# A change to a kernel

A Trainium2 kernel in raw Bass. Each change is traced through the code before it is run; then its result is given, and at the end why.

## The inputs

From the reference program:

~~~python
D_MODEL = 1024
BATCH = 1
SEQ = 256
DEPTH = 2
N_A = DEPTH // 2
N_B = DEPTH - N_A
LRU_WIDTH = D_MODEL
LRU_HEADS = 8
LRU_BLOCK = LRU_WIDTH // LRU_HEADS
LRU_CONV = 4
LRU_C = 8.0
N_HEADS = 8
HEAD_DIM = D_MODEL // N_HEADS
Q_BLOCK = 128
D_FF = 3 * D_MODEL
FFN_CONV = 3
DN_ALPHA = (2 * DEPTH) ** 0.25
DN_BETA = (8 * DEPTH) ** -0.25
LN_EPS = 1e-5
GRID_W = 64
CTX_LEN = 256
A_GROUPS = 4
A_GROUP_DIM = 128
A_WIDTH = A_GROUPS * A_GROUP_DIM
B_WIDTH = 512
CONV_WIDTH = 31
CONV_PAD = (CONV_WIDTH - 1) // 2
AB_IN = A_WIDTH + 2 * B_WIDTH
AB_MIX = A_WIDTH + B_WIDTH
C_HEADS = 4
C_KV_HEADS = 2
C_GROUP = C_HEADS // C_KV_HEADS
C_HEAD_DIM = 128
C_WIDTH = C_HEADS * C_HEAD_DIM
C_KV_WIDTH = C_KV_HEADS * C_HEAD_DIM
D_HEADS = 4
D_NOPE = 128
D_ROPE = 64
D_V = 128
Q_LORA = 384
KV_LORA = 256
D_WIDTH = D_HEADS * D_V
CD_IN = C_WIDTH + 2 * C_KV_WIDTH + Q_LORA + KV_LORA + D_ROPE
CD_MIX = C_WIDTH + D_WIDTH
ROPE_THETA = 10000.0
N_GROUPS = 4
EXPERTS_PER_GROUP = 8
TOP_K = 2
def setup_inputs(seed=0):
    out = dict(first_inputs(seed))
    for name, value in second_inputs(seed + 1).items():
        if name != "x":
            out[name + "_2"] = value
    return out
def setup_inputs(seed=0):
    import zlib
    import numpy as np
    out = dict(_drawn_inputs(seed))
    spreads = {}
    factors = {'lru_b_in': 3.617,
     'lru_conv_b': 4.266,
     'lru_b_gates': 8.0,
     'lru_b_out': 6.014,
     'ffn_conv_b': 6.565,
     'ctx_2': 3.014,
     'norm_mix_g_2': 3.889,
     'conv_b_2': 7.22,
     'conv_norm_g_2': 5.1,
     'q_norm_g_2': 8.0,
     'k_norm_g_2': 8.0,
     'cq_norm_g_2': 8.0,
     'ckv_norm_g_2': 8.0,
     'router_grp_b_2': 8.0,
     'router_exp_b_2': 5.64}
    for name, (base, spread) in spreads.items():
        noise = np.random.default_rng([zlib.crc32(name.encode()), seed]).standard_normal(out[name].shape)
        drawn = base * np.exp(spread * noise) if base else spread * noise
        out[name] = __import__('jax').numpy.asarray(drawn.astype(out[name].dtype))
    for name, factor in factors.items():
        out[name] = (out[name] * factor).astype(out[name].dtype)
    return out
~~~

## The kernel

This version passes the check below. Parts that the changes do not touch are left out, as marked.

~~~python
from contextlib import ExitStack
import numpy as np
import concourse.bass as bass
from concourse import mybir
ALU = mybir.AluOpType
ACT = mybir.ActivationFunctionType
AX = mybir.AxisListType
F32 = mybir.dt.float32
BF16 = mybir.dt.bfloat16
I32 = mybir.dt.int32
ds = bass.ds
P = 128
D = 1024
KT = D // P
S = 256
N2 = 2 * S
NH = 8
FF = 3 * D
CH = 512
NJ = FF // CH
MJ = CH // P
SLOTS = 6
MSLOTS = 6
ALPHA = (2 * 2) ** 0.25
LN_EPS = 1e-5
RMS_EPS = 1e-6
NE = 32
B = 64
NTOK = [2 * S, S]
NBLK = [2 * (((2 * n + NE * B) // B + 1) // 2) for n in NTOK]
CONV = 31
PADC = CONV // 2
GRID_W = 64
LN_MEAN, LN_STD, LN_VAR = 0, 2, 3
VEC = {}
_at = 0
for _name, _cols in [
    ("lru_b_in", 16), ("lru_conv_w", 4 * 8), ("lru_conv_b", 8), ("lru_b_gates", 16), ("lru_a", 8),
    ("lru_b_out", 8), ("ffn_conv_w", 2 * 3 * 48), ("ffn_conv_b", 2 * 48), ("ln_g", 4 * 8),
    ("ln_b", 4 * 8), ("c", 16), ("mod_b", 2 * 48), ("norm_mix_g", 16), ("norm_ffn_g", 16),
    ("conv_w", CONV * 4), ("conv_b", 4), ("conv_norm_g", 4), ("q_g", 1), ("k_g", 1), ("cq_g", 3),
    ("ckv_g", 2), ("final_g", 8),
]:
    VEC[_name] = _at
    _at += _cols
NVEC = _at
TAB = {}
_at = 0
for _name, _cols in [
    ("ident", 128), ("suffix", 128), ("before", 128), ("ones", 128), ("swap", 128), ("dft_d", 256),
    ("cos_l", 512), ("sin_l", 512), ("cos_c", 256), ("sin_c", 256), ("cos_d", 256), ("sin_d", 256),
    ("mask", 512), ("iota", 128), ("thresh", 8),
]:
    TAB[_name] = _at
    _at += _cols
NTAB = _at
def tables():
    t = np.zeros((P, NTAB), np.float32)
    p = np.arange(P)
    put = lambda name, a: t.__setitem__((slice(0, a.shape[0]), slice(TAB[name], TAB[name] + a.shape[1])), a)
    put("ident", np.eye(P))
    put("suffix", (p[:, None] >= p[None, :]).astype(np.float64))
    put("before", (p[:, None] < p[None, :]).astype(np.float64))
    put("ones", np.ones((P, P)))
    put("swap", (p[:, None] == (p[None, :] ^ 1)).astype(np.float64))
    ang = 2 * np.pi * np.outer(p, p) / P
    put("dft_d", np.concatenate([np.cos(ang), np.sin(ang)], 1) / np.sqrt(S * P))
    l = np.arange(S)
    ang = 2 * np.pi * (np.outer(l, l) % S) / S
    both = lambda a: a.reshape(2, P, S).transpose(1, 0, 2).reshape(P, 2 * S)
    put("cos_l", both(np.cos(ang)))
    put("sin_l", both(-np.sin(ang)))
    row, col = (l // GRID_W).astype(np.float32), (l % GRID_W).astype(np.float32)
    for name, dim in (("c", 128), ("d", 64)):
        nf = dim // 4
        inv = (np.float32(10000.0) ** (-np.arange(nf, dtype=np.float32) / np.float32(nf))).astype(np.float32)
        a = np.concatenate([inv[:, None] * row[None], inv[:, None] * col[None]], 0).astype(np.float64)
        cos, sin = np.repeat(np.cos(a), 2, 0), np.repeat(np.sin(a), 2, 0)
        sin[0::2] *= -1
        put("cos_" + name, cos)
        put("sin_" + name, sin)
    k = np.arange(S).reshape(2, P).T
    put("mask", (k[:, :, None] < l[None, None, :]).astype(np.float64).reshape(P, 2 * S))
    put("iota", np.tile(p, (P, 1)).astype(np.float64))
    put("thresh", np.tile(np.arange(8) * B, (P, 1)).astype(np.float64))
    return t
class Chain:
    def __init__(self, eng, sem):
        self.eng, self.sem, self.n, self.turn, self.per, self.start = eng, sem, 0, None, 0, 0
    def mark(self, ins):
        self.n += 1
        ins.then_inc(self.sem, 1)
        return self.n
    def wait(self, n):
        if self.turn is None:
            self.eng.wait_ge(self.sem, n)
        else:
            self.eng.wait_ge(self.sem, self.turn * self.per + n)
    def __call__(self, ins):
        self.wait(self.mark(ins))
    def loop(self, turn, per):
        self.turn, self.per, self.start = turn, per, self.n
    def end_loop(self, turns=None):
        assert self.n - self.start == self.per, (self.n - self.start, self.per)
        self.turn = None
        if turns is not None:
            self.n = self.start + self.per * turns
def build(nc, a):
    ctx = ExitStack()
    with ctx:
        def sb(name, shape, dt=F32):
            return ctx.enter_context(nc.sbuf_tensor(name, shape, dt))
        def sem(name):
            return ctx.enter_context(nc.semaphore(name))
        def sems(name, n):
            return [sem(f"{name}{i}") for i in range(n)]
        ring = sb("ring", [P, MSLOTS, KT * CH])
        X = sb("X", [P, KT, N2])
        H = sb("H", [P, KT, N2])
        S1 = sb("S1", [P, KT, N2])
        S2 = sb("S2", [P, KT, N2])
        S3 = sb("S3", [P, KT, N2])
        vec = sb("vec", [P, NVEC])
        tab = sb("tab", [P, NTAB])
        std = sb("std", [P, 2, N2])
        modv = sb("modv", [P, 2, 48, 2])
        gsv = sb("gsv", [P, 4, KT, 2])
        cs = sb("cs", [P, 16])
        sp = sb("sp", [P, 8, 8])
        rw = sb("rw", [P, 2, KT, 36])
        rb = sb("rb", [1, 2, 36])
        zb = sb("zb", [P, CH], BF16)
        rt = sb("rt", [P, 1024])
        dst = sb("dst", [P, 4, 2], I32)
        plan = sb("plan", [1, 2, 64], I32)
        T = ctx.enter_context(nc.psum_tensor("T", [P, 8, 512], F32))
        def tabv(name, n, off=0, rows=P):
            return tab[0:rows, TAB[name] + off:TAB[name] + off + n]
        def vc(name, i=0, n=1):
            return vec[:, VEC[name] + i:VEC[name] + i + n]
        ident, ones = tabv("ident", P), tabv("ones", P)
        def flat(t):
            return t[:, :, :].rearrange("p a n -> p (a n)")
        def part(t, off, *dims):
            n = int(np.prod(dims))
            v = flat(t)[:, off:off + n]
            if len(dims) == 2:
                return v.rearrange("p (a b) -> p a b", a=dims[0])
            if len(dims) == 3:
                return v.rearrange("p (a b c) -> p a b c", a=dims[0], b=dims[1])
            return v
        x1 = X[:, :, 0:S]
        y_rows = nc.dram_tensor("y_rows", (max(NBLK) * B, D), F32, kind="Internal").ap()
        def cols(w, n0, n):
            return w[:, n0:n0 + n].rearrange("(k p) n -> p k n", p=P)
        chunks, c0 = [], {}
        slot_of, nth, prev, _users = [], [], [], {}
        def add(name, sources, slots):
            c0[name] = len(chunks)
            for src, s_ in zip(sources, slots, strict=True):
                c = len(chunks)
                chunks.append(src)
                slot_of.append(s_)
                users = _users.setdefault(s_, [])
                prev.append(users[-1] if users else None)
                users.append(c)
                nth.append(len(users))
        def ffn_slots(a0, a1):
            return [x for j in range(NJ) for x in ((a0, a1)[j % 2], (a0, a1)[j % 2] + 1, 4, 4, 5)]
# ... lines 170 to 184 left out
        def slot(c, k=KT, n=CH):
            return ring[:, slot_of[c], 0:k * n].rearrange("p (k n) -> p k n", k=k)
        def mslot(s, k=KT, n=CH):
            return ring[:, s, 0:k * n].rearrange("p (k n) -> p k n", k=k)
# ... lines 189 to 199 left out
        def bank(u, n=2 * S):
            return T[:, u % 4, 0:n]
        def pair(u):
            return T[:, u % 4, :].rearrange("p (a n) -> p a n", a=2)
        def take(pe, u):
            if u >= 4:
                pe.wait_ge(free[u % 4], u // 4)
        def got(eng, u):
            eng.wait_ge(full[u % 4], u // 4 + 1)
        def read(eng, u):
            eng.wait_ge(free[u % 4], u // 4 + 1)
# ... lines 211 to 223 left out
        def pipelined(n, base):
            order = [("a", 0), ("a", 1)]
            for i in range(n):
                order.append(("b", i))
                if i >= 1:
                    order.append(("c", i - 1))
                if i + 2 < n:
                    order.append(("a", i + 2))
            order.append(("c", n - 1))
            return order, {key: base + j for j, key in enumerate(order)}
# ... lines 234 to 238 left out
        ln_src, ln_mean, ln_xc, ln_sq, ln_var = sem("ln_src"), sem("ln_mean"), sem("ln_xc"), sem("ln_sq"), sem("ln_var")
        ln_std, ln_nrm, x_ready = sem("ln_std"), sem("ln_nrm"), sem("x_ready")
        f_full, f_id, f_conv, f_gelu = sem("f_full"), sem("f_id"), sem("f_conv"), sem("f_gelu")
        g_ready, g_used = sem("g_ready"), sem("g_used")
        mod_acc_ready, mod_sum, mod_out = sem("mod_acc_ready"), sem("mod_sum"), sem("mod_out")
        mod_row, mod_turned = sem("mod_row"), sem("mod_turned")
        at_ln, at_l, at_e, at_w0, at_w = sem("at_ln"), sem("at_l"), sem("at_e"), sem("at_w0"), sem("at_w")
        gs_ready = sem("gs_ready")
        n_sq, n_ms, n_std, n_nrm, h_ready = sem("n_sq"), sem("n_ms"), sem("n_std"), sem("n_nrm"), sem("h_ready")
        ln_rs, ln_bc, n_rs, n_bc = sem("ln_rs"), sem("ln_bc"), sem("n_rs"), sem("n_bc")
        yc_ready, yn_ready, yb_ready = sem("yc_ready"), sem("yn_ready"), sem("yb_ready")
        act_own, dve_own = sem("act_own"), sem("dve_own")
        s_out = sem("s_out")
        r = {k: sem(k) for k in (
            "ge", "gx", "m_ready", "dest", "planned", "zeroed", "m_full", "sg", "hm", "hT_full", "hT", "xT", "tr",
            "y_full", "m_act", "oh", "oh_own", "y_all", "cb")}
        for k, n in (("landed", MSLOTS), ("y_st", 2), ("cg", 4)):
            r[k] = sems(k, n)
        cd_sq, cd_qk, cd_n, cd_rot = sem("cd_sq"), sem("cd_qk"), sem("cd_n"), sem("cd_rot")
        so_m, so_n = sem("so_m"), sem("so_n")
        block = ctx.enter_context(nc.Block())
        N_CONST, N_LATE = 2, 5
        att_order, att_u = pipelined(NH, u0["att"])
        so_order, so_u = pipelined(16, u0["soft"])
        def first_turn(eng, l):
            return 1 + eng.value_load(plan[0:1, 0, 0:1], min_val=NE // 2 - 1, max_val=NBLK[0] // 2 - 1) if l else 0
        def final_turn(eng, l, t0):
            return t0 + eng.value_load(plan[0:1, l, 0:1], min_val=NE // 2 - 1, max_val=NBLK[l] // 2 - 1)
        def turn_of_layer(i, t0, l):
            return i if l == 0 else nc.s_assert_within(i - t0, 0, NBLK[l] // 2 - 1, skip_runtime_bounds_check_because=
                                                       "the loop runs from t0 over at most that many turns")
        ybr, xp, xbr, gi, gr, av = (part(S1, 0, 8, S), part(S1, 2048, 8, S), part(S2, 0, 8, S),
                                    part(S2, 2048, 8, S), part(S3, 0, 8, S), part(S3, 2048, 8, S))
# ... lines 272 to 278 left out
        U = part(S2, 0, 4, 2, S + 2 * PADC)
# ... lines 280 to 282 left out
        yb = part(S3, 1024, 2, 512)
# ... lines 284 to 291 left out
        def kt8(t, k, n=S):
            return t[:, k, 0:n]
        TT = [NTOK[l] // P for l in range(2)]
        nsq0 = [0, 4, 6, 10, 14, 18]
        ACT_F = ACT.Identity
        @block.sync
        def _(sp_):
# ... lines 299 to 312 left out
            def static(c):
                if prev[c] is not None:
                    released(prev[c])
                src = chunks[c]
                k, n = src.shape[1], src.shape[2]
                sp_.dma_start(slot(c, k, n), src).then_inc(w_landed[slot_of[c]], 16)
            def ffn(l):
# ... lines 320 to 323 left out
                down = down.rearrange("(f p) n -> p f n", p=P)
                def load(i, p, j, peeled=False):
                    src = (up[:, :, ds(i * (2 * CH) + p * CH, CH)], up[:, :, ds(i * (2 * CH) + (p * CH + FF), CH)],
                           mw[:, :, ds(i * (4 * CH) + 2 * p * CH, CH)], mw[:, :, ds(i * (4 * CH) + (2 * p + 1) * CH, CH)],
                           down[:, ds(i * (2 * MJ) + p * MJ, MJ), :])[j]
                    c = base + 5 * p + j
                    if peeled:
                        released(prev[c])
                    else:
                        released(prev[c + 10], i - 1)
                    sp_.dma_start(slot(c, src.shape[1], src.shape[2]), src).then_inc(w_landed[slot_of[c]], 16)
                def pair_of_turns(i, peeled=False):
                    load(i, 0, 0, peeled)
                    if not peeled:
                        load(i - 1, 1, 3)
                    for p, j in ((0, 1), (0, 2), (0, 4), (1, 0), (0, 3), (1, 1), (1, 2), (1, 4)):
                        load(i, p, j, peeled)
# ... lines 341 to 344 left out
            def moe(l):
                weights = (a["exp_w_gate"], a["exp_w_up"], a["exp_w_down"])
                def load(m, w):
                    if m % 3 == 2:
                        src, dst_ = w.rearrange("e (c p a) n -> p (e c) (a n)", c=2, p=P), mslot(m, 2, 2 * D)
                    else:
                        src, dst_ = w.rearrange("e (p k) n -> p (e k n)", p=P), ring[:, m, :]
                    sp_.dma_start(dst_, src).then_inc(r["landed"][m], 16)
                for m in (3, 4, 5, 2, 0, 1):
                    released(max(c for c in _users[m] if c < before_moe[l]))
                    load(m, weights[m % 3][l][m // 3:m // 3 + 1])
                sp_.wait_ge(r["planned"], l + 1)
                t0 = first_turn(sp_, l)
                tl = final_turn(sp_, l, t0)
                def expert_of(i, s):
                    at = turn_of_layer(i, t0, l)
                    return sp_.value_load(plan[0:1, l, ds(at * 2 + (1 + s), 1)], min_val=0, max_val=NE - 1)
                def gate_up(i, s, e):
                    sp_.wait_ge(r["m_full"], 2 * i + (s + 1))
                    for j in range(2):
                        load(3 * s + j, weights[j][l][ds(e, 1)])
                def down(i, s, e):
                    sp_.wait_ge(r["y_full"], 2 * i + (s + 1))
                    load(3 * s + 2, weights[2][l][ds(e, 1)])
                gate_up(t0 + 1, 0, expert_of(t0 + 1, 0))
                with sp_.Fori(t0 + 1, tl) as i:
                    a0, b0 = expert_of(i, 0), expert_of(i, 1)
                    gate_up(i, 1, b0)
                    down(i, 0, a0)
                    gate_up(i + 1, 0, expert_of(i + 1, 0))
                    down(i, 1, b0)
                a0, b0 = expert_of(tl, 0), expert_of(tl, 1)
                gate_up(tl, 1, b0)
                down(tl, 0, a0)
                down(tl, 1, b0)
                if l == 0:
                    sp_.wait_ge(r["y_full"], tl * 2 + 4)
                    for t in range(TT[0]):
                        sp_.wait_ge(r["cg"][t], 32)
            for c in range(0, c0["ffn0"]):
                static(c)
# ... lines 386 to 396 left out
        def _(pe):
            def landed(c):
                pe.wait_ge(w_landed[slot_of[c]], 16 * nth[c])
            def dense(c, n_tiles, rhs, u, width, k_tiles=KT, n=CH, m0=0, ready=None):
# ... lines 401 to 413 left out
            def quarter_sums(x, n, start, stop, bank_=7):
                for q in range(4):
                    ins = pe.matmul(T[32 * q:32 * q + 32, bank_, 0:n // 4], ones[:, 0:32], x[:, q * n // 4:(q + 1) * n // 4],
                                    start=start, stop=stop)
                return ins
            def spread(n, bank_=6):
                for q in range(4):
                    ins = pe.matmul(T[:, bank_, q * n // 4:(q + 1) * n // 4], ident[:, 32 * q:32 * q + 1].to_broadcast([P, P]),
                                    std[:, 1, 0:n // 4], start=True, stop=True)
                return ins
            def keep_busy(n, bank_=5):
                for _ in range(n):
                    pe.matmul(T[:, bank_, :], zb[:, 0:P], zb[:, :], start=True, stop=True)
# ... lines 427 to 451 left out
            def ffn(l):
                base = c0[f"ffn{l}"]
                with pe.Fori(0, NJ // 2) as i:
                    for p in range(2):
                        ca, cb, cd = (base + 5 * p + j for j in (0, 1, 4))
                        wa, wb, wd = slot(ca), slot(cb), slot(cd, MJ, D)
                        def up(m):
                            pe.wait_ge(f_conv, i * 8 + (4 * p + 24 * l + m + 1))
                            for h, w in ((0, wa), (1, wb)):
                                for k in range(KT):
                                    if p == 0 and m == 0 and h == 0:
                                        pe.wait_ge(x_ready, 16 * l + k + 1)
                                    ins = pe.matmul(T[:, m % 2, h * S:(h + 1) * S], w[:, k, m * P:(m + 1) * P],
                                                    x1[:, k, :], start=(k == 0), stop=(k == KT - 1))
                            ins.then_inc(f_full, 1)
                        def down(m):
                            pe.wait_ge(g_ready, i * 8 + (4 * p + 24 * l + m + 3))
                            for d in range(KT):
                                ins = pe.matmul(T[:, 4 + d // 2, (d % 2) * S:(d % 2 + 1) * S], wd[:, m, d * P:(d + 1) * P],
                                                gT[:, m % 2, :], start=False, stop=False, skip_group_check=True)
                            ins.then_inc(g_used, 1)
                        pe.wait_ge(w_landed[slot_of[ca]], i * 16 + 16 * nth[ca])
                        pe.wait_ge(w_landed[slot_of[cb]], i * 16 + 16 * nth[cb])
                        up(0)
                        up(1)
# ... lines 477 to 493 left out
            def norm_sums(r, k_tiles=KT, n=N2, sq=S1, off=0):
                for k in range(k_tiles):
                    if k % 2 == 0:
                        pe.wait_ge(n_sq, nsq0[r] + k // 2 + 1)
                    ins = quarter_sums(sq[:, off + k, 0:n], n, k == 0, k == k_tiles - 1)
                ins.then_inc(n_ms, 1)
            def norm_spread(r, n=N2):
                pe.wait_ge(n_rs, r + 1)
                spread(n).then_inc(n_bc, 1)
            def norm(r, k_tiles=KT, n=N2, sq=S1, off=0):
                norm_sums(r, k_tiles, n, sq, off)
                keep_busy(6)
                norm_spread(r, n)
                keep_busy(6)
# ... lines 508 to 545 left out
            def experts(l):
# ... lines 547 to 549 left out
                    pe.sem_inc(r["y_full"], 2)
                def turn_tokens(i):
                    pe.wait_ge(r["xT"], 2 * i + 1)
                    pe.wait_ge(r["oh"], i + 1)
                    for k in range(KT):
                        for t in range(TT[l]):
                            ins = pe.matmul(T[:, 6 + k // 4, (k % 4) * P:(k % 4 + 1) * P],
                                            hrow[:, t, k * P:(k + 1) * P], onehot[:, t, :],
                                            start=(t == 0), stop=(t == TT[l] - 1))
                    ins.then_inc(r["tr"], 1)
                def up(i, s):
                    pe.wait_ge(r["landed"][3 * s], 16 * i + 16)
                    pe.wait_ge(r["landed"][3 * s + 1], 16 * i + 16)
                    pe.wait_ge(r["xT"], 2 * i + (s + 2))
                    for k in range(KT):
                        for c in range(2):
                            ins = pe.matmul(T[c * B:(c + 1) * B, s, :].rearrange("p (g n) -> p g n", g=2),
                                            xgT[:, k, s * B:(s + 1) * B],
                                            ring[:, 3 * s:3 * s + 2, k * CH + c * 256:k * CH + (c + 1) * 256],
                                            start=(k == 0), stop=(k == KT - 1))
                    ins.then_inc(r["m_full"], 1)
                def turn_hidden(i, s):
                    pe.wait_ge(r["hm"], 2 * i + (s + 1))
                    for j in range(2):
                        ins = pe.transpose(T[:, 2, j * P:(j + 1) * P], hm[:, s, j * P:(j + 1) * P], ident)
                    ins.then_inc(r["hT_full"], 1)
                def down(i, s):
                    pe.wait_ge(r["landed"][3 * s + 2], 16 * i + 16)
                    pe.wait_ge(r["m_act"], 2 * i + (s + 1))
                    pe.wait_ge(r["hT"], 2 * i + (s + 1))
                    wd = mslot(3 * s + 2, MJ, D)
                    for f in range(MJ):
                        off = (f % 2) * P + (f // 2) * B
                        for n in range(2):
                            ins = pe.matmul(T[n * B:(n + 1) * B, 4 + s, :], hT[:, s, off:off + B],
                                            wd[:, f, n * 512:(n + 1) * 512], start=(f == 0), stop=(f == MJ - 1))
                    ins.then_inc(r["y_full"], 1)
                for j in range(1, 5):
                    if 2 * TT[l] >= j:
# ... lines 589 to 608 left out
            def combine(l):
                tt = TT[l]
                pe.wait_ge(r["cb"], 4 + 2 * l)
                per = 4 // tt
                for k in range(KT):
# ... lines 614 to 733 left out
            def out_ab(m, tiles):
                for k in tiles:
                    if k >= 4:
                        pe.wait_ge(yb_ready, k - 3)
                    rhs = S1[:, k, :] if k < 4 else S3[:, k - 4, :]
                    ins = pe.matmul(bank(u + m), slot(c + m // 4)[:, k, (m % 4) * P:(m % 4 + 1) * P], rhs,
                                    start=(k == 0), stop=(k == KT - 1))
                return ins
# ... lines 742 to 836 left out
            for j in range(3):
                take(pe, u + j)
                rhs = qk[:, j, :] if j < 2 else qk[:, 2:4, 0:S]
                out = bank(u + j) if j < 2 else pair(u + j)
                pe.matmul(out, tabv("swap", P), rhs, start=True, stop=True).then_inc(full[(u + j) % 4], 1)
            u = u0["rope_d"]
            read(pe, u0["uq"] + 3)
            for j in range(3):
                take(pe, u + j)
                rhs = part(S2, 2560 + 512 * j, 512)[0:64, :] if j < 2 else kr[0:64, 0:S]
                pe.matmul(bank(u + j, 512 if j < 2 else S)[0:64, :], tabv("swap", 64, rows=64), rhs,
                          start=True, stop=True).then_inc(full[(u + j) % 4], 1)
            keep_busy(28)
            pe.wait_ge(cd_rot, 2)
# ... lines 851 to 885 left out
        def _(act):
            own = Chain(act, act_own)
            A = nc.scalar.activation
            def layer_norm(i):
                for j in range(4):
                    act.wait_ge(ln_xc, 4 * i + j + 1)
                    A(lsq[:, 2 * j:2 * j + 2, :], lxc[:, 2 * j:2 * j + 2, :], ACT.Square).then_inc(ln_sq, 1)
                act.wait_ge(ln_var, i + 1)
                A(std[:, 0, 0:S // 4], T[:, LN_VAR, 0:S // 4], ACT.Sqrt, scale=1.0 / D, bias=LN_EPS).then_inc(ln_std, 1)
                for k in range(KT):
                    act.wait_ge(ln_nrm, 8 * i + k + 1)
                    A(x1[:, k, :], lns[:, k, :], ACT_F, bias=vc("ln_b", 8 * i + k)).then_inc(x_ready, 1)
            def ffn(l):
                with act.Fori(0, NJ // 2) as i:
                    for t, m in ((t, t % 4) for t in range(8)):
                        for h in range(2):
# ... lines 902 to 906 left out
                            A(hab[:, m % 2, h, :], T[:, m % 2, h * S:(h + 1) * S], ACT_F,
                              scale=vec[:, ds(i * 8 + (VEC["ffn_conv_w"] + cw), 1)],
                              bias=vec[:, ds(i * 8 + (VEC["ffn_conv_b"] + cb), 1)]).then_inc(f_id, 1)
                        act.wait_ge(f_conv, i * 8 + (24 * l + t + 3))
                        A(hab[:, m % 2, 0, :], hab[:, m % 2, 0, :], ACT.Gelu_apprx_tanh).then_inc(f_gelu, 1)
                        if m == 3:
                            act.wait_ge(mod_sum, i * 2 + (t // 4 + NJ * l + 1))
                            A(mrow, T[:, 2, :], ACT.Copy).then_inc(mod_row, 1)
            def norm(r, src, k_tiles=KT, n=N2, sq=S1, off=0, wait=None, shift=None):
                for j in range(k_tiles // 2):
                    if wait is not None:
                        wait(2 * j + 1)
                    A(sq[:, off + 2 * j:off + 2 * j + 2, 0:n], src[:, 2 * j:2 * j + 2, 0:n],
# ... lines 920 to 931 left out
            def evac(u, out, n=512, rows=P, in_=None, scale=1.0, func=ACT_F, bias=0.0):
                got(act, u)
                A(out, bank(u, n)[0:rows, :] if in_ is None else in_, func, scale=scale, bias=bias)\
                    .then_inc(free[u % 4], 1)
            def route(l):
                tt = TT[l]
                u = u0[f"lgT{l}"]
                evac(u, lgT[:, 0:tt * P], in_=bank(u, tt * P)[0:36, :])
                nc.scalar.preload_act_table(ACT.Exp)
                for j in range(2 * tt):
                    u = u0[f"rows{l}"] + j
                    evac(u, hrow[:, j // 2, :].rearrange("p (k q) -> p k q", k=KT)[:, :, (j % 2) * 64:(j % 2 + 1) * 64],
                         in_=bank(u).rearrange("p (q k) -> p k q", k=KT))
                act.wait_ge(r["ge"], l + 1)
                A(rt[:, 512:512 + 5 * tt], rt[:, 512:512 + 5 * tt], ACT.Exp).then_inc(r["gx"], 1)
            def experts(l):
                nc.scalar.preload_act_table(ACT.Silu)
                act.wait_ge(r["planned"], l + 1)
                t0 = first_turn(act, l)
                tl = final_turn(act, l, t0)
                if l == 0:
                    for s in range(2):
                        act.sem_inc(r["y_st"][s], 32)
                    act.sem_inc(r["m_act"], 2)
                act.wait_ge(r["zeroed"], 16 * 4)
                def gate(i, s):
                    act.wait_ge(r["m_full"], 2 * i + (s + 3))
                    A(sg[:, s, :], T[:, s, 0:256], ACT.Silu).then_inc(r["sg"], 1)
                def store(i, s):
                    at = turn_of_layer(i, t0, l)
                    act.wait_ge(r["y_st"][s], 32 * i + 32)
                    act.wait_ge(r["y_full"], 2 * i + (s + 3))
                    A(yb[:, s, :], T[:, 4 + s, :], ACT.Copy).then_inc(r["m_act"], 1)
                    act.wait_ge(r["m_act"], 2 * i + (s + 3))
                    for n in range(2):
                        act.dma_start(y_rows[ds(at * (2 * B) + s * B, B), n * 512:(n + 1) * 512],
                                      yb[n * B:(n + 1) * B, s, :]).then_inc(r["y_st"][s], 16)
                gate(t0, 0)
                with act.Fori(t0, tl) as i:
                    gate(i, 1)
                    store(i, 0)
                    gate(i + 1, 0)
                    store(i, 1)
                gate(tl, 1)
                store(tl, 0)
                store(tl, 1)
                for s in range(2):
                    act.wait_ge(r["y_st"][s], tl * 32 + 64)
                act.sem_inc(r["y_all"], 1)
            act.dma_start(x1, a["xT"].rearrange("(k p) n -> p k n", p=P)).then_inc(s_const, 16)
            act.dma_start(vec[:, :], a["vec"]).then_inc(s_const, 16)
            act.wait_ge(s_const, 16 * N_CONST)
            act.dma_start(tab[:, :], a["tab"]).then_inc(s_tab, 16)
            act.wait_ge(s_sp, 1)
            A(sp[:, 1, :], sp[:, 0, :], ACT.Exp, scale=-1.0).then_inc(s_sp, 1)
            act.wait_ge(s_const, 16 * N_CONST)
            A(cs[:, :], vc("c", 0, 16), ACT.Sigmoid).then_inc(s_cs, 1)
            for i in range(4):
                u = u0["lru_x"] + i
                got(act, u)
                for j in range(2):
                    m = 2 * i + j
                    ins = A(xp[:, m, :], pair(u)[:, j, :], ACT_F, bias=vc("lru_b_in", 8 + m))
                ins.then_inc(free[u % 4], 1)
            def gelu_branch(i, u):
                got(act, u)
                for j in range(2):
                    m = 2 * i + j
                    ins = A(ybr[:, m, :], pair(u)[:, j, :], ACT.Gelu_apprx_tanh, bias=vc("lru_b_in", m))
                ins.then_inc(free[u % 4], 1)
# ... lines 1002 to 1101 left out
            for n in range(16 + 2):
                if n < 16:
# ... lines 1104 to 1109 left out
                    A(pp[:, n % 2, :], bank(so_u["a", n]), ACT.Exp, scale=scale, bias=rt[:, 2 * n:2 * n + 1],
                      accum_out=rt[:, 64 + 2 * n:65 + 2 * n]).then_inc(free[so_u["a", n] % 4], 1)
                if n >= 2:
                    h, t = (n - 2) // 2, n % 2
# ... lines 1114 to 1119 left out
        def _(dve):
            own = Chain(dve, dve_own)
            V = nc.vector
            STT = V.scalar_tensor_tensor
            def layer_norm(i):
                dve.wait_ge(ln_mean, i + 1)
                for j in range(4):
                    STT(out=lxc[:, 2 * j:2 * j + 2, :], in0=T[:, LN_MEAN:LN_MEAN + 1, 0:S].to_broadcast([P, 2, S]), scalar=-1.0 / D,
                        in1=lns[:, 2 * j:2 * j + 2, :], op0=ALU.mult, op1=ALU.add).then_inc(ln_xc, 1)
                dve.wait_ge(ln_std, i + 1)
                V.reciprocal(std[:, 1, 0:S // 4], std[:, 0, 0:S // 4]).then_inc(ln_rs, 1)
                dve.wait_ge(ln_bc, i + 1)
                dve.wait_ge(ln_xc, 4 * i + 4)
                for k in range(KT):
                    STT(out=lns[:, k, :], in0=lxc[:, k, :], scalar=vc("ln_g", 8 * i + k), in1=T[:, LN_STD, 0:S],
                        op0=ALU.mult, op1=ALU.mult).then_inc(ln_nrm, 1)
            def residual(units, i):
                for j, u in enumerate(units):
                    got(dve, u)
                    for h in range(2):
                        k = 2 * j + h
                        ins = STT(out=lns[:, k, :], in0=x1[:, k, :], scalar=ALPHA, in1=pair(u)[:, h, :],
                                  op0=ALU.mult, op1=ALU.add)
                    ins.then_inc(free[u % 4], 1)
            def ffn(l):
# ... lines 1145 to 1150 left out
                with dve.Fori(0, NJ // 2) as i:
                    own.loop(i, 2 * (4 * 3 + 30))
                    def mod_steps(p, first, n):
                        for q in range(first, first + n):
                            j, k, v = q // 16, (q // 2) % 8, q % 2
# ... lines 1156 to 1173 left out
                        def tap(h, w, shift):
                            cw = 3 * 48 * l + w * 48 + 24 * h + t
                            return STT(out=hab[:, b, h, shift:S], in0=T[:, b, h * S:(h + 1) * S - shift],
                                       scalar=vec[:, ds(i * 8 + (VEC["ffn_conv_w"] + cw), 1)],
                                       in1=hab[:, b, h, shift:S], op0=ALU.mult, op1=ALU.add)
# ... lines 1179 to 1207 left out
            def norm(r, gain, n=N2, out=H, q=None):
                dve.wait_ge(n_std, r + 1)
                V.reciprocal(std[:, 1, 0:n // 4], std[:, 0, 0:n // 4]).then_inc(n_rs, 1)
                dve.wait_ge(n_bc, r + 1)
                for k in range(KT):
                    for v in range(n // S):
                        ins = STT(out=out[:, k, v * S:(v + 1) * S], in0=X[:, k, v * S:(v + 1) * S],
                                  scalar=gain(k, v), in1=T[:, 6, v * S:(v + 1) * S], op0=ALU.mult, op1=ALU.mult)
                    ins.then_inc(n_nrm, 1)
            def add_gated(u, k, l, which, width, half_=None):
                for v in range(width // S):
                    src = bank(u)[:, v * S:(v + 1) * S] if half_ is None else pair(u)[:, half_, :]
                    ins = STT(out=X[:, k, v * S:(v + 1) * S], in0=src, scalar=modv[:, l, which * 8 + k, v:v + 1],
                              in1=X[:, k, v * S:(v + 1) * S], op0=ALU.mult, op1=ALU.add)
                return ins
            rel = rt[:, 720:728]
            def rows(l, turn, n):
                step = 4 // TT[l]
                for t in range(TT[l]):
                    oh = onehot[:, t, :]
                    V.tensor_scalar(oh, tabv("iota", P), rel[:, t:t + 1], None, ALU.is_equal)\
                        .then_inc(r["oh_own"], step)
                    dve.wait_ge(r["oh_own"], (0 if turn is None else turn * 5) + (n + step * (t + 1)))
                    ins = STT(out=oh, in0=tabv("iota", P), scalar=rel[:, 4 + t:5 + t], in1=oh, op0=ALU.is_equal,
                              op1=ALU.add)
                ins.then_inc(r["oh"], 1)
            def route(l):
                tt = TT[l]
# ... lines 1236 to 1252 left out
                G, E = lg[:, :, 0:4], lg[:, :, 4:36]
# ... lines 1254 to 1280 left out
                nth = NTOK[l] // B
                V.tensor_copy(cnt, bank(u + 1, NE)).then_inc(free[(u + 1) % 4], 1)
                read(dve, u + 1)
                own(V.tensor_tensor(tmp_th(nth), cnt.unsqueeze(2).to_broadcast([P, NE, nth]),
# ... lines 1285 to 1305 left out
                rows(l, first_turn(dve, l) if l else None, -l)
                nb_ = NBLK[l]
                nx = nb_ - NE
                cmp_ = flat(H)[0:1, 0:nx * NE].rearrange("p (b e) -> p b e", b=nx)
                io = tab[0:1, TAB["iota"]:TAB["iota"] + nb_]
                fl = rt[0:1, 880:880 + nb_ + 1]
                for j in range(1, 3):
                    read(dve, u0[f"rows{l}"] + 2 * tt - j)
                own(V.tensor_copy(fl[:, 1:NE + 1], io[:, 0:NE]))
                own(V.tensor_tensor(cmp_, ends[0:1, :].unsqueeze(1).to_broadcast([1, nx, NE]),
                                    io[:, 0:nx].unsqueeze(2).to_broadcast([1, nx, NE]), ALU.is_le))
                own(V.tensor_reduce(fl[:, NE + 1:nb_ + 1].unsqueeze(2), cmp_, AX.X, ALU.add))
                own(V.tensor_scalar(fl[:, NE + 1:nb_ + 1], fl[:, NE + 1:nb_ + 1], float(NE - 1), None, ALU.min))
                own(V.tensor_scalar(cmp_[:, 0, 0:nx // 2], io[:, 0:nx // 2], 2.0, ends[0:1, NE - 1:NE], ALU.mult,
                                    ALU.is_lt))
                own(V.tensor_reduce(fl[:, 0:1], cmp_[:, 0, 0:nx // 2], AX.X, ALU.add))
                own(V.tensor_scalar(fl[:, 0:1], fl[:, 0:1], float(NE // 2 - 1), None, ALU.add))
                V.tensor_copy(plan[0:1, l, 0:nb_ + 1], fl).then_inc(r["planned"], 1)
            def tmp_th(nth):
                return rt[:, 384:384 + NE * nth].rearrange("p (e j) -> p e j", e=NE)
            def experts(l):
                t0 = first_turn(dve, l)
                dve.wait_ge(r["planned"], l + 1)
                tl = final_turn(dve, l, t0)
                def tokens(i, s):
                    if s == 0:
                        dve.wait_ge(r["tr"], i + 1)
                    V.tensor_copy(xgT[:, :, s * B:(s + 1) * B],
                                  T[:, 6:8, :].rearrange("p a (k n) -> p (a k) n", k=4)[:, :, s * B:(s + 1) * B])\
                        .then_inc(r["xT"], 1)
                def gated(i, s):
                    dve.wait_ge(r["sg"], 2 * i + (s + 1))
                    paired = lambda v: v.rearrange("p (q a) -> p a q", a=2)
                    V.tensor_tensor(hm[:, s, :].rearrange("p (a q) -> p a q", a=2), paired(sg[:, s, :]),
                                    paired(T[:, s, 256:512]), ALU.mult).then_inc(r["hm"], 1)
                def hidden(i, s):
                    dve.wait_ge(r["hT_full"], 2 * i + (s + 1))
                    V.tensor_copy(hT[:, s, :], T[:, 2, 0:256]).then_inc(r["hT"], 1)
                tokens(t0, 0)
                tokens(t0, 1)
                with dve.Fori(t0, tl) as i:
                    V.tensor_scalar(rel, rel, -float(P), None, ALU.add).then_inc(r["oh_own"], 1)
                    dve.wait_ge(r["oh_own"], i * 5 + (5 - l))
                    rows(l, i, 5 - l)
                    gated(i, 0)
                    hidden(i, 0)
                    tokens(i + 1, 0)
                    gated(i, 1)
                    tokens(i + 1, 1)
                    hidden(i, 1)
                for s in range(2):
                    gated(tl, s)
                    hidden(tl, s)
            def combine(l):
# ... lines 1360 to 1363 left out
                for t in range(tt):
                    dve.wait_ge(r["cg"][t], 32 * (l + 1))
                    own(V.tensor_scalar(g0[:, t, :], g0[:, t, :], w1[:, t:t + 1], None, ALU.mult))
                    STT(out=g0[:, t, :], in0=g1[:, t, :], scalar=w2[:, t:t + 1], in1=g0[:, t, :],
                        op0=ALU.mult, op1=ALU.add).then_inc(r["cb"], 1)
                per = 4 // tt
                for k in range(KT):
# ... lines 1371 to 1437 left out
            for h in range(NH + 1):
# ... lines 1439 to 1447 left out
                if h >= 1:
                    b = (h - 1) % 2
                    dve.wait_ge(at_w0, h)
                    V.tensor_tensor(zw[:, b, :], zw[:, b, :], mask, ALU.mult).then_inc(at_w, 1)
                if h < NH:
                    b = h % 2
# ... lines 1454 to 1476 left out
            def gated(m):
                u = u0["in_ab"] + 2 * m + 1
                got(dve, u)
                read(dve, u - 1)
                ins = V.tensor_tensor(U[:, m, :, PADC:PADC + S], pair(u),
                                      S1[:, 4 + m, :].rearrange("p (a n) -> p a n", a=2), ALU.mult)
                ins.then_inc(free[u % 4], 1)
                read(dve, u)
            def tap(m, t):
                y = S3[:, m, :].rearrange("p (a n) -> p a n", a=2)
                w = vc("conv_w", 4 * t + m)
                if t == 0:
                    ins = V.tensor_scalar(y, U[:, m, :, 0:S], w, vc("conv_b", m), ALU.mult, ALU.add)
                else:
                    own.wait(last[m])
                    ins = STT(out=y, in0=U[:, m, :, t:t + S], scalar=w, in1=y, op0=ALU.mult, op1=ALU.add)
                if t < CONV - 1:
                    last[m] = own.mark(ins)
                else:
                    ins.then_inc(yc_ready, 1)
# ... lines 1497 to 1601 left out
        def _(pool):
            pool.wait_ge(s_tab, 16)
            for dst_, src in (
                (X[:, :, S:N2], a["ctxT"].rearrange("(k p) n -> p k n", p=P)),
                (rw[:, 0], a["router_w"][0].rearrange("(k p) n -> p k n", p=P)),
                (rw[:, 1], a["router_w"][1].rearrange("(k p) n -> p k n", p=P)),
                (rb[:, 0], a["router_b"][0:1]), (rb[:, 1], a["router_b"][1:2]),
            ):
                pool.dma_start(dst_, src).then_inc(s_late, 16)
            pool.wait_ge(s_zero, 1)
            pool.wait_ge(x_ready, 32)
            zv = zb[:, :].bitcast(F32)
            y_init = y_rows.rearrange("(q p b) (a n) -> q p (b a) n", q=4, p=P, n=CH // 2)
            for q in range(4):
                pool.dma_start(y_init[q], zv.unsqueeze(1).to_broadcast([P, y_init.shape[2], CH // 2]))\
                    .then_inc(r["zeroed"], 16)
            def moe(l):
                tt = TT[l]
                pool.wait_ge(r["zeroed"], 16 * 4)
                pool.wait_ge(r["dest"], l + 1)
                pool.wait_ge(r["y_all"], l + 1)
                g = [part(S1, 0, 4, D), part(S2, 0, 4, D)]
                for t in range(tt):
                    for k in range(2):
                        pool.indirect_dma_start(g[k][:, t, :], None, y_rows,
                                                bass.IndirectOffsetOnAxis(ap=dst[:, t, k:k + 1], axis=0))\
                            .then_inc(r["cg"][t], 16)
            moe(0)
            moe(1)
            pool.wait_ge(n_nrm, 8 * 5)
            src = H[:, :, 0:S]
            pool.dma_start(a["out"].rearrange("(k p) n -> p k n", p=P), src).then_inc(s_out, 16)
            pool.wait_ge(s_out, 16)
def kernel(**inputs):
    import numpy as _np
    import concourse.bacc as _bacc
    from concourse import mybir as _mybir
    from concourse.bass_utils import run_bass_kernel_spmd as _run
    g = {k: _np.ascontiguousarray(v) for k, v in inputs.items()}
    def tiles(v):
        return v.reshape(-1, 128).T
# ... lines 1643 to 1661 left out
    aps = {k: nc.dram_tensor("in_" + k, v.shape, _mybir.dt.from_np(v.dtype), kind="ExternalInput").ap()
           for k, v in arrays.items()}
    aps["out"] = nc.dram_tensor("out", (1024, 256), _mybir.dt.float32, kind="ExternalOutput").ap()
# ... lines 1665 to 1668 left out
~~~

## The check

Each version is built for the chip and then run in the instruction-level simulator with its race detector on. The run must end, and the outputs must be finite and agree with the reference within bounds. A version can fail by a data race, a semaphore race, a deadlock, NaN or inf, wrong values, a read of memory that it has not written, or a refusal by the build. The simulator fills memory that was never written with NaN and refuses most reads of bytes that still belong to an earlier tile.

## Change 1, to the kernel above

~~~diff
--- before.py
+++ after.py
@@ -21,6 +21,7 @@
 MJ = CH // P
 SLOTS = 6
 MSLOTS = 6
+ALONE = 14
 ALPHA = (2 * 2) ** 0.25
 LN_EPS = 1e-5
 RMS_EPS = 1e-6
@@ -49,7 +50,7 @@
 for _name, _cols in [
     ("ident", 128), ("suffix", 128), ("before", 128), ("ones", 128), ("swap", 128), ("dft_d", 256),
     ("cos_l", 512), ("sin_l", 512), ("cos_c", 256), ("sin_c", 256), ("cos_d", 256), ("sin_d", 256),
-    ("mask", 512), ("iota", 128), ("thresh", 8),
+    ("mask", 512), ("iota", 128), ("thresh", 8), ("row_at", 2),
 ]:
     TAB[_name] = _at
     _at += _cols
@@ -83,6 +84,7 @@
     put("mask", (k[:, :, None] < l[None, None, :]).astype(np.float64).reshape(P, 2 * S))
     put("iota", np.tile(p, (P, 1)).astype(np.float64))
     put("thresh", np.tile(np.arange(8) * B, (P, 1)).astype(np.float64))
+    put("row_at", np.stack([p % B, 2 * (p % B) + p // B], 1).astype(np.float64))
     return t
 class Chain:
     def __init__(self, eng, sem):
@@ -133,6 +135,7 @@
         rt = sb("rt", [P, 1024])
         dst = sb("dst", [P, 4, 2], I32)
         plan = sb("plan", [1, 2, 64], I32)
+        rows_to = sb("rows_to", [P, 2 * ALONE], I32)
         T = ctx.enter_context(nc.psum_tensor("T", [P, 8, 512], F32))
         def tabv(name, n, off=0, rows=P):
             return tab[0:rows, TAB[name] + off:TAB[name] + off + n]
@@ -251,8 +254,8 @@
         s_out = sem("s_out")
         r = {k: sem(k) for k in (
             "ge", "gx", "m_ready", "dest", "planned", "zeroed", "m_full", "sg", "hm", "hT_full", "hT", "xT", "tr",
-            "y_full", "m_act", "oh", "oh_own", "y_all", "cb")}
-        for k, n in (("landed", MSLOTS), ("y_st", 2), ("cg", 4)):
+            "y_full", "m_act", "oh", "oh_own", "y_to", "y_all", "cb")}
+        for k, n in (("landed", MSLOTS), ("y_out", 2), ("y_sc", 2), ("y_st", 4), ("cg", 4)):
             r[k] = sems(k, n)
         cd_sq, cd_qk, cd_n, cd_rot = sem("cd_sq"), sem("cd_qk"), sem("cd_n"), sem("cd_rot")
         so_m, so_n = sem("so_m"), sem("so_n")
@@ -950,33 +953,50 @@
                 t0 = first_turn(act, l)
                 tl = final_turn(act, l, t0)
                 if l == 0:
-                    for s in range(2):
+                    for s in range(4):
                         act.sem_inc(r["y_st"][s], 32)
                     act.sem_inc(r["m_act"], 2)
                 act.wait_ge(r["zeroed"], 16 * 4)
                 def gate(i, s):
                     act.wait_ge(r["m_full"], 2 * i + (s + 3))
                     A(sg[:, s, :], T[:, s, 0:256], ACT.Silu).then_inc(r["sg"], 1)
-                def store(i, s):
-                    at = turn_of_layer(i, t0, l)
-                    act.wait_ge(r["y_st"][s], 32 * i + 32)
+                def hand_over(q, s, first=False):
+                    i = t0 + q
+                    if not first:
+                        act.wait_ge(r["y_sc"][s], 16 * q + 16 * ALONE * l)
                     act.wait_ge(r["y_full"], 2 * i + (s + 3))
                     A(yb[:, s, :], T[:, 4 + s, :], ACT.Copy).then_inc(r["m_act"], 1)
                     act.wait_ge(r["m_act"], 2 * i + (s + 3))
+                    act.sem_inc(r["y_out"][l], 1)
+                def store(q, s):
+                    i = t0 + q
+                    act.wait_ge(r["y_sc"][s], 16 * ALONE * (l + 1))
+                    act.wait_ge(r["y_st"][2 * l + s], 32 * q + (32 - 32 * ALONE))
+                    act.wait_ge(r["y_full"], 2 * i + (s + 3))
+                    A(yb[:, s, :], T[:, 4 + s, :], ACT.Copy).then_inc(r["m_act"], 1)
+                    act.wait_ge(r["m_act"], 2 * i + (s + 3))
+                    at = nc.s_assert_within(q, ALONE, NBLK[l] // 2 - 1, skip_runtime_bounds_check_because=
+                                            "the loop runs over at most that many turns")
                     for n in range(2):
                         act.dma_start(y_rows[ds(at * (2 * B) + s * B, B), n * 512:(n + 1) * 512],
-                                      yb[n * B:(n + 1) * B, s, :]).then_inc(r["y_st"][s], 16)
+                                      yb[n * B:(n + 1) * B, s, :]).then_inc(r["y_st"][2 * l + s], 16)
+                def turn(q, out, **how):
+                    gate(t0 + q, 1)
+                    out(q, 0, **how)
+                    gate(t0 + q + 1, 0)
+                    out(q, 1, **how)
                 gate(t0, 0)
-                with act.Fori(t0, tl) as i:
-                    gate(i, 1)
-                    store(i, 0)
-                    gate(i + 1, 0)
-                    store(i, 1)
+                turn(0, hand_over, first=True)
+                with act.Fori(1, ALONE) as q:
+                    turn(q, hand_over)
+                ql = tl - t0
+                with act.Fori(ALONE, ql) as q:
+                    turn(q, store)
                 gate(tl, 1)
-                store(tl, 0)
-                store(tl, 1)
+                store(ql, 0)
+                store(ql, 1)
                 for s in range(2):
-                    act.wait_ge(r["y_st"][s], tl * 32 + 64)
+                    act.wait_ge(r["y_st"][2 * l + s], 32 * ql + (64 - 32 * ALONE))
                 act.sem_inc(r["y_all"], 1)
             act.dma_start(x1, a["xT"].rearrange("(k p) n -> p k n", p=P)).then_inc(s_const, 16)
             act.dma_start(vec[:, :], a["vec"]).then_inc(s_const, 16)
@@ -1321,6 +1341,11 @@
                 own(V.tensor_reduce(fl[:, 0:1], cmp_[:, 0, 0:nx // 2], AX.X, ALU.add))
                 own(V.tensor_scalar(fl[:, 0:1], fl[:, 0:1], float(NE // 2 - 1), None, ALU.add))
                 V.tensor_copy(plan[0:1, l, 0:nb_ + 1], fl).then_inc(r["planned"], 1)
+                n, io, to = 2 * ALONE, TAB["iota"], rt[:, 880:880 + 2 * ALONE]
+                own(V.tensor_scalar(to, tab[:, io:io + n], float(2 * B), tabv("row_at", 1, 1), ALU.mult, ALU.add))
+                own(V.tensor_scalar(cnt, cnt, tabv("row_at", 1), float(2 ** 20), ALU.is_le, ALU.mult))
+                own(V.tensor_tensor(to, to, cnt[:, 0:n], ALU.add))
+                V.tensor_copy(rows_to[:, :], to).then_inc(r["y_to"], 1)
             def tmp_th(nth):
                 return rt[:, 384:384 + NE * nth].rearrange("p (e j) -> p e j", e=NE)
             def experts(l):
@@ -1615,9 +1640,16 @@
             for q in range(4):
                 pool.dma_start(y_init[q], zv.unsqueeze(1).to_broadcast([P, y_init.shape[2], CH // 2]))\
                     .then_inc(r["zeroed"], 16)
+            y_halves = y_rows.rearrange("r (h n) -> (r h) n", h=2)
             def moe(l):
                 tt = TT[l]
                 pool.wait_ge(r["zeroed"], 16 * 4)
+                pool.wait_ge(r["y_to"], l + 1)
+                for b in range(2 * ALONE):
+                    pool.wait_ge(r["y_out"][l], b + 1)
+                    pool.indirect_dma_start(y_halves, bass.IndirectOffsetOnAxis(ap=rows_to[:, b:b + 1], axis=0),
+                                            yb[:, b % 2, :], None, bounds_check=2 * B * max(NBLK) - 1, oob_is_err=False)\
+                        .then_inc(r["y_sc"][b % 2], 16)
                 pool.wait_ge(r["dest"], l + 1)
                 pool.wait_ge(r["y_all"], l + 1)
                 g = [part(S1, 0, 4, D), part(S2, 0, 4, D)]
~~~

### Trace

1. The hunks in order.
- `ALONE = 14`: the number of turns handed to the Pool scatter.
- `TAB` gains `row_at`, 2 columns; `NTAB` grows by 2.
- `tables()` fills `row_at` with `p % B` and `2 * (p % B) + p // B`.
- New SBUF tensor `rows_to` [128, 28] int32, 112 bytes a partition.
- New semaphores `y_to`, `y_out[0..1]`, `y_sc[0..1]`; `y_st` grows to 4.
- ScalarE `experts`: turns 0 to 13 use `hand_over`, turns 14 to `ql` use `store`; touches `yb`, PSUM banks 4 and 5, `y_rows`.
- VectorE `route`: four new instructions on `rt[:, 880:908]`, `cnt`, `rows_to`.
- Pool `moe`: 28 indirect scatters from `yb` into `y_halves`.

2. Loop bounds. `NBLK[0] = 2*(((1024+2048)//64+1)//2) = 48` and `NBLK[1] = 2*(((512+2048)//64+1)//2) = 40`. `plan[0, l, 0]` is at least 15, so `ql` runs from 15 to 23 in layer 0 and from 15 to 19 in layer 1. `Fori(ALONE, ql)` has at least one trip, and `at` stays in [14, NBLK/2-1]. The sequence of gates and copies matches the old loop, so `m_full`, `y_full`, `m_act` and `sg` keep their counts.

3. `y_sc` against the copy into `yb`. Block b = 2q+s increments `y_sc[s]` by 16. In layer 0, q=1 waits for 16, q=7 for 112 and q=13 for 208, each the scatter of turn q-1. `store` waits for 16*14 = 224, all 14 scatters. In layer 1, q=1 waits for 240, q=13 for 432 and `store` for 448. Can a second scatter be in flight on one semaphore? Scatter q needs `y_out`, raised only after the wait for scatter q-1, so one DMA at a time feeds `y_sc[s]`. The `first` turn of layer 1 skips the wait, but ScalarE already waited for 224 and for `y_st` in layer 0.

4. `y_out`. The `sem_inc` is a sequencer step, and it follows `act.wait_ge(r["m_act"], 2 * i + (s + 3))`, which the copy raises on completion. The scatter therefore reads a finished `yb`. Each layer has its own `y_out`, counted 1 to 28 by one engine.

5. `y_st[2l+s]`, preset to 32. At q=14 the wait is 32*14+32-448 = 32, met by the preset. At q=15 it is 64, both DMAs of q=14. After q=ql the value is 32+32(ql-13) = 32ql-384, and the final wait is 32ql+64-448 = 32ql-384. The counts agree, and `y_all` follows both stores and scatters, which orders the gathers.

6. Scatter indices. Partition p of `yb[:, s, :]` holds row `p % 64`, half `p // 64`. The row of `y_halves` is 2*(64b + p%64) + p//64 = 128b + `row_at[1]`, which is what `tab[iota] * 128 + row_at[1]` gives; the largest is 128*27+127 = 3583, under the bound 6143. `iota` is tiled on all partitions. Where `cnt <= p % 64` the index gains 2^20 and falls out of bounds with `oob_is_err=False`; the sums are below 2^24, exact in fp32. Blocks 0 to 31 belong to experts 0 to 31 by `fl[:, 1:NE + 1] = io[:, 0:NE]`, so column b of `cnt` fits block b, provided `cnt` still holds counts; lines 1285 to 1305 are left out. Valid indices are unique.

7. `rows_to` across layers. The layer 1 write must follow the layer 0 scatters. VectorE `combine` waits on `cg`, the gathers follow `y_all`, and `y_all` follows `y_sc` at 224, so that order is closed. Pool reads it after `y_to >= l + 1`.

8. The neighbours of the new VectorE instructions. The one before is `V.tensor_copy(plan[0:1, l, 0:nb_ + 1], fl).then_inc(r["planned"], 1)`, with `fl = rt[0:1, 880:880 + nb_ + 1]`, columns 880 to 928 in layer 0. It is not wrapped in `own`, so no wait follows it. The next instruction writes `to = rt[:, 880:880 + 2 * ALONE]`, columns 880 to 907 on all partitions, partition 0 included. So a read of `rt[0, 880:908]` is followed by a write of the same bytes. Is there a wait between them? `own(...)` calls `self.wait(self.mark(ins))` after the instruction is issued, so it holds back only later instructions. The wait `dve.wait_ge(r["planned"], l + 1)` comes in `experts`, after `route` has ended. No printed line orders the pair by semaphore.

9. Does queue order close it? The Trainium skill, "VectorE: DVE Perf Modes", states that the drain after an operation is a start-to-start gap and no visibility fence, and that an instruction that is not held starts before the earlier one finishes. By its model, both instructions take a first SBUF input in quadrant 0 and write in quadrant 0. The `plan` copy has no pointer scalar, so the new `tensor_scalar` is not held. Its stale-data measurements concern read after write; for write after read on one engine the Trainium skill does not say whether the chip can go wrong. The Trainium skill, "PSUM — Partial Sum Buffer", calls the VectorE queue strict FIFO, which is an order of issue. The overlap on partition 0 therefore has no completion order, in both layers and on every schedule. An early overwrite would put 0, 128, 256 and so on into `plan` in place of the turn count and expert numbers.

10. The rest of that block. The in-place `cnt` update follows an `own` wait, and the printed earlier reader of `cnt` is wrapped in `own`. `to + cnt` and the copy into `rows_to` each follow an `own` wait. In layer 1 the write of `fl` comes long after `y_to` was waited on by Pool and carried back through `cg`. All operands are SBUF fp32 starting at partition 0, with an int32 output as for `plan`.

11. Skipped rows of `y_rows` keep the zeros ordered by `zeroed >= 64`, or layer 0 values, and no token index should name them. Scatter blocks 0 to 27 and store blocks from 28 on are disjoint rows. The space grows by 120 bytes a partition. Pool waits form no cycle: `y_out` depends on ScalarE, which depends only on the previous scatter.

12. Weighing. The semaphore counts, index arithmetic and cross-engine orders all close. The open item is step 8: the write of `to` over `fl` directly behind the unwaited copy into `plan`, reached in `route(0)`, ahead of any scatter. It depends on no data and no timing. The doubt is whether the detector counts a same-engine write after read as unordered; if it accepts queue order, nothing else printed fails. A possible later fault is a changed `cnt` in the lines left out. The forecast is a data race on `rt[0, 880:908]`.

Verdict before the run: it fails with a data race (chance of passing: 36 in 100).

### Result

The version failed with a data race.

~~~text
RaceCondition: Single-core race (core 0)
WRITE(rt) without proper synchronization with prior op READ(rt) which is DVE instruction #1113, but this WRITE is only synchronized with DVE instructions through #1112.
Prior Instruction I-8154 : DVE TensorCopy wait:S[dve_own]>=749 out=[dt.int32@plan_set:[[128, 1], [1, 49]]] in=[dt.float32@rt_set+880:[[1024, 1], [1, 49]]]  update:S[planned]++1
Current Instruction I-8155 : DVE TensorScalarPtr out=[dt.float32@rt_set+880:[[1024, 128], [1, 28]]] in=[dt.float32@tab_set+3456:[[3594, 128], [1, 28]], 128, dt.float32@tab_set+3593:[[3594, 128], [1, 1]]] op0=AluOpType.mult reverse0=False op1=AluOpType.add reverse1=False apply_transpose=False is_tensor_scalar_addr=False is_scalar_tensor_tensor=False is_tensor_tensor_scan=False negate_second_output=False  update:S[dve_own]++1
~~~

## Why change 1 failed

Another version passed the same check. Against the failing version:

~~~diff
--- before.py
+++ after.py
@@ -951,10 +951,11 @@
                 nc.scalar.preload_act_table(ACT.Silu)
                 act.wait_ge(r["planned"], l + 1)
                 t0 = first_turn(act, l)
-                tl = final_turn(act, l, t0)
+                ql = final_turn(act, l, 0)
+                tl = t0 + ql
                 if l == 0:
                     for s in range(4):
-                        act.sem_inc(r["y_st"][s], 32)
+                        act.sem_inc(r["y_st"][s], 32 * (ALONE + 1))
                     act.sem_inc(r["m_act"], 2)
                 act.wait_ge(r["zeroed"], 16 * 4)
                 def gate(i, s):
@@ -971,7 +972,7 @@
                 def store(q, s):
                     i = t0 + q
                     act.wait_ge(r["y_sc"][s], 16 * ALONE * (l + 1))
-                    act.wait_ge(r["y_st"][2 * l + s], 32 * q + (32 - 32 * ALONE))
+                    act.wait_ge(r["y_st"][2 * l + s], 32 * q + 32)
                     act.wait_ge(r["y_full"], 2 * i + (s + 3))
                     A(yb[:, s, :], T[:, 4 + s, :], ACT.Copy).then_inc(r["m_act"], 1)
                     act.wait_ge(r["m_act"], 2 * i + (s + 3))
@@ -989,14 +990,13 @@
                 turn(0, hand_over, first=True)
                 with act.Fori(1, ALONE) as q:
                     turn(q, hand_over)
-                ql = tl - t0
                 with act.Fori(ALONE, ql) as q:
                     turn(q, store)
                 gate(tl, 1)
                 store(ql, 0)
                 store(ql, 1)
                 for s in range(2):
-                    act.wait_ge(r["y_st"][2 * l + s], 32 * ql + (64 - 32 * ALONE))
+                    act.wait_ge(r["y_st"][2 * l + s], 32 * ql + 64)
                 act.sem_inc(r["y_all"], 1)
             act.dma_start(x1, a["xT"].rearrange("(k p) n -> p k n", p=P)).then_inc(s_const, 16)
             act.dma_start(vec[:, :], a["vec"]).then_inc(s_const, 16)
@@ -1341,7 +1341,7 @@
                 own(V.tensor_reduce(fl[:, 0:1], cmp_[:, 0, 0:nx // 2], AX.X, ALU.add))
                 own(V.tensor_scalar(fl[:, 0:1], fl[:, 0:1], float(NE // 2 - 1), None, ALU.add))
                 V.tensor_copy(plan[0:1, l, 0:nb_ + 1], fl).then_inc(r["planned"], 1)
-                n, io, to = 2 * ALONE, TAB["iota"], rt[:, 880:880 + 2 * ALONE]
+                n, io, to = 2 * ALONE, TAB["iota"], rt[:, 936:936 + 2 * ALONE]
                 own(V.tensor_scalar(to, tab[:, io:io + n], float(2 * B), tabv("row_at", 1, 1), ALU.mult, ALU.add))
                 own(V.tensor_scalar(cnt, cnt, tabv("row_at", 1), float(2 ** 20), ALU.is_le, ALU.mult))
                 own(V.tensor_tensor(to, to, cnt[:, 0:n], ALU.add))
~~~

The copy `V.tensor_copy(plan[0:1, l, 0:nb_ + 1], fl)` (I-8154) reads `rt` columns 880 to 928 on partition 0. That is 49 elements, `NBLK[0] + 1`, so the layer is 0. It increments `planned` and is not wrapped in `own`.

The next VectorE instruction, the new `tensor_scalar` (I-8155), writes `to = rt[:, 880:880 + 2 * ALONE]`, columns 880 to 907 on 128 partitions, and carries no wait. `own` waits after its instruction, so the last wait, `dve_own>=749`, covers #1112 and leaves the copy, #1113, uncovered.

The deciding rule comes from the message: on VectorE, a write over bytes that an earlier instruction of the same engine reads needs a wait or an explicit drain between the two, and queue order does not count. In the kernel before the change, no printed line wrote those bytes between the copy and `dve.wait_ge(r["planned"], l + 1)` in `experts`.

The repair moves `to` to `rt[:, 936:936 + 2 * ALONE]`, columns 936 to 963, past the end of `fl` at 928. The two accesses no longer share bytes, which cures the fault. The other hunks are in ScalarE `experts`: they load `ql` directly and raise the `y_st` preset and both `y_st` waits by 448. They do not touch `rt`, and the runs do not show whether they were needed.

The Trainium skill, "VectorE: DVE Perf Modes", measures stale data for same-engine read after write and gives no measurement for write after read, so harm on a chip is unsettled (not run).

The trace in hindsight. Step 8 decided it: it named the pair, the overlap on columns 880 to 907, and the missing wait.

Step 11 is false in "depends only on the previous scatter": `hand_over` also waits on `y_full` and `m_act`, and `gate` on `m_full`.

The result settles the doubt of step 12 for VectorE: the detector counts a write after read on that engine, with no wait or explicit drain between, as unordered. The passing version keeps the `cnt` instructions and its values agree, so the second suspicion, a changed `cnt`, does not show in the simulator.

Steps 6 and 10 (contents and placement of `cnt`) and step 11 (no token index names a skipped row) rested on left-out lines.

To carry over. When a change appends VectorE instructions that reuse scratch columns, compare their output range with the inputs and outputs of the earlier VectorE instructions that no wait covers yet, above all the one just before, and where they share bytes check that a wait that covers the earlier instruction's completion, or an explicit drain, stands between them. A helper that waits after its own instruction does not order that instruction behind an unwrapped predecessor.
